# A change to a kernel

A Trainium2 kernel in Tile. Each change is traced through the code before it is run; then its result is given, and at the end why.

## The inputs

From the reference program:

~~~python
D_MODEL = 1024
BATCH = 1
SEQ = 1024
DEPTH = 1
CTX_LEN = 256
GRID_W = 64
ATTN_HEADS = 4
ATTN_HEAD_DIM = 64
ATTN_V_DIM = 2 * ATTN_HEAD_DIM
ATTN_QK_W = ATTN_HEADS * 2 * ATTN_HEAD_DIM
ATTN_V_W = ATTN_HEADS * ATTN_V_DIM
CONV_W = 512
CONV_K = 3
MIX_W = ATTN_V_W + CONV_W
PROJ_W = 2 * ATTN_QK_W + ATTN_V_W + 3 * CONV_W
Q_BLOCK = 128
ROPE_BASE = 10000.0
ROT_AXIS = ATTN_HEAD_DIM // 2
N_EXPERTS = 16
CAP_FACTOR = 2
D_EXPERT = 1024
EPS = 1e-6
kernel_name = "hybrid_diffattn_shortconv_ecmoe_dit"
_drawn_inputs = setup_inputs
def setup_inputs(seed: int = 0) -> dict:
    key = jax.random.key(seed)
    ks = jax.random.split(key, 24)
    f32 = jnp.float32
    nrm = lambda k, shape, s: jax.random.normal(k, shape, f32) * s
    gain = lambda k: 1.0 + 0.05 * jax.random.normal(k, (DEPTH, D_MODEL), f32)
    return {
        "x": nrm(ks[0], (BATCH, SEQ, D_MODEL), 1.0),
        "c": nrm(ks[1], (BATCH, D_MODEL), 1.0),
        "ctx": nrm(ks[2], (BATCH, CTX_LEN, D_MODEL), 1.0),
        "c_ctx": nrm(ks[3], (D_MODEL,), 1.0),
        "w_ada": nrm(ks[4], (DEPTH, D_MODEL, 6 * D_MODEL), 0.5 * D_MODEL ** -0.5),
        "b_ada": nrm(ks[5], (DEPTH, 6 * D_MODEL), 0.01),
        "norm_pre_mix": gain(ks[6]),
        "norm_post_mix": gain(ks[7]),
        "norm_pre_ffn": gain(ks[8]),
        "norm_post_ffn": gain(ks[9]),
        "w_in": nrm(ks[10], (DEPTH, D_MODEL, PROJ_W), D_MODEL ** -0.5),
        "conv_w": nrm(ks[11], (DEPTH, CONV_K, CONV_W), CONV_K ** -0.5),
        "lambda_q1": nrm(ks[12], (DEPTH, ATTN_HEAD_DIM), 0.1),
        "lambda_k1": nrm(ks[13], (DEPTH, ATTN_HEAD_DIM), 0.1),
        "lambda_q2": nrm(ks[14], (DEPTH, ATTN_HEAD_DIM), 0.1),
        "lambda_k2": nrm(ks[15], (DEPTH, ATTN_HEAD_DIM), 0.1),
        "subln_g": 1.0 + 0.05 * jax.random.normal(ks[16], (DEPTH, ATTN_V_DIM), f32),
        "w_out": nrm(ks[17], (DEPTH, MIX_W, D_MODEL), MIX_W ** -0.5),
        "w_router": nrm(ks[18], (DEPTH, D_MODEL, N_EXPERTS), D_MODEL ** -0.5),
        "w_gate": nrm(ks[19], (DEPTH, N_EXPERTS, D_MODEL, D_EXPERT), D_MODEL ** -0.5),
        "w_up": nrm(ks[20], (DEPTH, N_EXPERTS, D_MODEL, D_EXPERT), D_MODEL ** -0.5),
        "w_down": nrm(ks[21], (DEPTH, N_EXPERTS, D_EXPERT, D_MODEL), D_EXPERT ** -0.5),
    }
def setup_inputs(seed=0):
    import zlib
    import numpy as np
    out = dict(_drawn_inputs(seed))
    spreads = {}
    factors = {'norm_post_ffn': 3.813,
     'lambda_q1': 2.726,
     'lambda_q2': 8.0,
     'lambda_k2': 3.059,
     'subln_g': 3.413}
    for name, (base, spread) in spreads.items():
        noise = np.random.default_rng([zlib.crc32(name.encode()), seed]).standard_normal(out[name].shape)
        drawn = base * np.exp(spread * noise) if base else spread * noise
        out[name] = __import__('jax').numpy.asarray(drawn.astype(out[name].dtype))
    for name, factor in factors.items():
        out[name] = (out[name] * factor).astype(out[name].dtype)
    return out
~~~

## The kernel

This version passes the check below. Parts that the changes do not touch are left out, as marked.

~~~python
import math
from collections import deque
from contextlib import ExitStack
import numpy as np
import concourse.bass as bass
import concourse.tile as tile
from concourse import bacc, bass_isa, mybir
from concourse.bass_utils import run_bass_kernel_spmd
F32 = mybir.dt.float32
F32R = mybir.dt.float32r
BF = mybir.dt.bfloat16
I32 = mybir.dt.int32
AF = mybir.ActivationFunctionType
OP = mybir.AluOpType
AX = mybir.AxisListType
PSUM = bass.MemoryType.PSUM
DRAM = bass.MemoryType.DRAM
P = 128
D = 1024
T = 1024
NCTX = 256
NK = T + NCTX
H = 4
E = 16
CAP = 128
KT = 8
EPS = 1e-6
LAM_INIT = 0.8 - 0.6 * math.exp(-0.3 * 0)
SWAP = list(range(16, 32)) + list(range(16))
RAW = 6
KW = 4 * NK
NPA = 22
NPB = 14
NSP = 4
SKEW = 2
# ... lines 36 to 38 left out
FE = (6, 6, 6, 6)
FO = (6, 4, 4, 4)
NFO = 3
def consts():
# ... lines 43 to 51 left out
    cos = np.tile(np.cos(ang).T, (2, 1)).astype(f)
    sin = np.tile((np.sin(ang) * sign).T, (2, 1)).astype(f)
# ... lines 54 to 60 left out
    return {
        "rope": np.ascontiguousarray(np.stack([cos, sin], 1)),
        "ident": np.eye(P, dtype=f),
        "iota": np.tile(np.arange(P, dtype=f), (P, 1)),
# ... lines 65 to 67 left out
def prep(x, c, ctx, c_ctx, w_ada, b_ada, norm_pre_mix, norm_post_mix, norm_pre_ffn,
# ... lines 69 to 71 left out
    A = {}
# ... lines 73 to 78 left out
    A["b2"] = np.tile(a(b_ada)[0, None, :2 * D], (2, 1))
# ... lines 80 to 99 left out
    A.update(consts())
    return {k: np.ascontiguousarray(v) for k, v in A.items()}
def build(tc, nc, I, out, dbg=None):
    V, S, G, PE, SY = nc.vector, nc.scalar, nc.gpsimd, nc.tensor, nc.sync
    dbg = dbg or {}
    EN = mybir.EngineType
    def f(ap):
        return ap.bitcast(F32)
    def split(hi, lo, src):
        S.activation(hi, src, AF.Copy)
        V.tensor_sub(lo, src, f(hi))
    def mm3(ps, wh, wl, mh, ml, first, last):
        PE.matmul(ps, wh, mh, start=first, stop=False)
        PE.matmul(ps, wh, ml, start=False, stop=False)
        PE.matmul(ps, wl, mh, start=False, stop=last)
    es = ExitStack()
    with es:
        es.enter_context(tc.manual_schedule(engines={EN.PE, EN.SP}))
        cp = es.enter_context(tc.tile_pool(name="cp", bufs=1))
        sm = es.enter_context(tc.tile_pool(name="sm", bufs=4))
        dr = es.enter_context(tc.tile_pool(name="dr", bufs=1, space=DRAM))
        pgA = es.enter_context(tc.tile_pool(name="pgA", bufs=NPA))
        psB = es.enter_context(tc.tile_pool(name="psB", bufs=3, space=PSUM))
        def pool(stack, name, bufs=1, **kw):
            return stack.enter_context(tc.tile_pool(name=name, bufs=bufs, reuse_waits="tile", **kw))
        def page(p, name, dt=F32, shape=(P, D)):
            return p.tile(list(shape), dt, name=name, tag="pg")
        def bank(shape, name):
            return psB.tile(list(shape), F32, name=name, tag="b")
        def rsqrt_steps(ss, n, w):
            z = sm.tile([P, 5, w], F32, name=f"nz{w}")
            x, i, y, nh, t = (z[:, k, :] for k in range(5))
            i = i.bitcast(I32)
            V.tensor_scalar(x, ss, 1.0 / n, EPS, op0=OP.mult, op1=OP.add)
            V.tensor_scalar(i, x.bitcast(I32), 1, None, op0=OP.logical_shift_right)
            V.tensor_scalar(y.bitcast(I32), i, -1.0, float(0x5F3759DF), op0=OP.mult, op1=OP.add)
            V.tensor_scalar(nh, x, -0.5, None, op0=OP.mult)
            for _ in range(3):
                yield y
                if w == 1:
                    V.scalar_tensor_tensor(t, y, nh[:, 0:1], y, op0=OP.mult, op1=OP.mult)
                else:
                    V.tensor_mul(t, y, y)
                    V.tensor_mul(t, t, nh)
                V.scalar_tensor_tensor(y, t, 1.5, y, op0=OP.add, op1=OP.mult)
            yield y
        def rsqrt(ss, n, w=1):
            for y in rsqrt_steps(ss, n, w):
                pass
            return y
        qS = [dr.tile([KT, 64, 2, 2, P], F32, name=f"qS{h}") for h in range(H)]
        kS = [dr.tile([P, 2, NK], F32, name=f"kS{h}") for h in range(H)]
        vS = dr.tile([H, P, 2, 10, P], F32, name="vS")
        mS = dr.tile([KT, P, 2, KT, P], F32, name="mS")
        bS = dr.tile([4, 1, D], F32, name="bS")
        xnS = dr.tile([T, D], F32, name="xnS")
        ffS = dr.tile([T, D], F32, name="ffS")
        def const(n, shape, dt=F32, eng=SY):
            t = cp.tile(shape, dt, name=n)
            eng.dma_start(out=t, in_=I[n])
            return t
        cv = const("cv", [P, KT, 2])
        npm = const("npm", [P, KT])
        ident = const("ident", [P, P])
        ones = cp.tile([P, 1], F32, name="ones")
        V.memset(ones, 1.0)
        onesr = cp.tile([P, P], F32R, name="onesr")
        V.tensor_copy(out=onesr, in_=ones.to_broadcast([P, P]))
        onesb = cp.tile([P, P], BF, name="onesb")
        V.memset(onesb, 1.0)
        silu = cp.tile([P, KT, 2], F32, name="silu")
        sg_ = cp.tile([P, KT, 2], F32, name="sgm")
        S.activation(sg_, cv, AF.Exp, scale=-1.0)
        V.tensor_scalar(sg_, sg_, 1.0, None, op0=OP.add)
        V.reciprocal(sg_, sg_)
        V.tensor_mul(silu, cv, sg_)
        aF = cp.tile([P, KT, 2], F32, name="aF")
        shF = cp.tile([P, KT, 2], F32, name="shF")
        xh, xl = [], []
        eP = ExitStack()
        psA = pool(eP, "psA0", 5, space=PSUM)
        def acc(name="acc"):
            return psA.tile([P, 512], F32, name=name, tag="acc")
        e1 = ExitStack()
        xcp = pool(e1, "xcp")
        ch = [xcp.tile([P, NCTX], F32R, name=f"ch{k}") for k in range(KT)]
        cl = [xcp.tile([P, NCTX], F32R, name=f"cl{k}") for k in range(KT)]
        def wblock(cb):
            raw = page(pgA, "wraw", shape=(P, KT, P))
            SY.dma_start(out=raw, in_=I["wF"][cb])
            wh = page(pgA, "wh", F32R, (P, KT, P))
            wl = page(pgA, "wl", F32R, (P, KT, P))
            split(wh, wl, raw)
            return wh, wl
        e0 = ExitStack()
        wap = pool(e0, "wa", 3)
        xp = pool(e0, "xp")
        jp = pool(e0, "jp", 2)
        mrow = jp.tile([2, 2 * D], F32, name="mrow", bufs=1)
        SY.dma_start(out=mrow, in_=I["b2"])
        pm = [acc("pmod") for _ in range(4)]
        for kk in range(KT):
            w = wap.tile([P, 2 * D], F32, name="wa")
            SY.dma_start(out=w, in_=I["wa1"][:, kk, :])
            for q in range(4):
                PE.matmul(pm[q][0:2, :], silu[:, kk, :], w[:, q * 512:q * 512 + 512], start=(kk == 0),
# ... lines 206 to 214 left out
        V.tensor_copy(out=shF, in_=pmT[:, 0])
        V.scalar_tensor_tensor(aF, pmT[:, 1], 1.0, npm[:, :, None].to_broadcast([P, KT, 2]), op0=OP.add, op1=OP.mult)
        for kt in range(KT):
# ... lines 218 to 220 left out
        def load_x(grp):
            w = len(grp)
            ss = sm.tile([P, w], F32, name=f"ssx{w}")
            for j, i in enumerate(grp):
                xt[i] = xp.tile([P, D], F32, name=f"x{i}")
                src = I["x"][i * P:(i + 1) * P, :] if i < 8 else I["ctx"][(i - 8) * P:(i - 7) * P, :]
                SY.dma_start(out=xt[i], in_=src)
                junk = jp.tile([P, D], BF, name="junk")
                S.activation(junk, xt[i], AF.Square, accum_out=ss[:, j:j + 1])
            r = rsqrt(ss, D, w)
            for j, i in enumerate(grp):
                V.tensor_scalar(xt[i], xt[i], r[:, j:j + 1], None, op0=OP.mult)
        def xpose(i0, n, ci, hi, lo, kt):
            ps = bank([P, 512], "pT")
            for j in range(n):
                PE.transpose(out=ps[:, j * P:(j + 1) * P], in_=xt[i0 + j][:, kt * P:(kt + 1) * P], identity=ident)
            w = n * P
            full = jp.tile([P, 512], F32, name="full")
            S.activation(full[:, :w], ps[:, :w], AF.Identity, bias=shF[:, kt, ci:ci + 1], scale=aF[:, kt, ci:ci + 1])
            split(hi, lo, full[:, :w])
        def proj(ps, w, hf):
            sl = slice(hf * 512, hf * 512 + 512)
            for kt in range(KT):
                mm3(ps, w[0][:, kt, :], w[1][:, kt, :], xh[kt][:, sl], xl[kt][:, sl], kt == 0, kt == KT - 1)
# ... lines 245 to 249 left out
        for kt in range(KT):
# ... lines 251 to 253 left out
        for kt in range(4):
            xpose(4, 4, 0, xh[kt][:, 512:1024], xl[kt][:, 512:1024], kt)
        proj(a0[2], wq, 0)
        for kt in range(4, 8):
            xpose(4, 4, 0, xh[kt][:, 512:1024], xl[kt][:, 512:1024], kt)
        proj(a0[1], wk, 1)
        for kt in range(KT):
            xpose(8, 2, 1, ch[kt], cl[kt], kt)
        proj(a0[3], wq, 1)
        for kt in range(KT):
            mm3(a0[4][:, :NCTX], wk[0][:, kt, :], wk[1][:, kt, :], ch[kt], cl[kt], kt == 0, kt == KT - 1)
        e0.close()
        ap = pool(e1, "a1", 2)
        cst = pool(e1, "ropec")
        vp = pool(e1, "wv", 9)
        acp = pool(e1, "acp")
        w5 = wblock(5)
        rope = cst.tile([P, 2, T], F32, name="rope")
        SY.dma_start(out=rope, in_=I["rope"])
        def put(src, hi, lo, scale=None):
            if scale is None:
                split(hi, lo, src)
            else:
                S.activation(hi, src, AF.Copy, scale=scale)
                V.scalar_tensor_tensor(lo, src, scale, f(hi), op0=OP.mult, op1=OP.subtract)
        def rot(ps, c0):
            t1 = ap.tile([P, 512], F32, name="t1")
            t2 = ap.tile([P, 512], F32, name="t2")
            V.tensor_mul(t1, ps, rope[:, 0, c0:c0 + 512])
            V.stream_shuffle(t2, ps, SWAP)
            V.tensor_mul(t2, t2, rope[:, 1, c0:c0 + 512])
            V.tensor_add(t1, t1, t2)
            return t1
        def hilo():
            return ap.tile([P, 512], F32R, name="hi"), ap.tile([P, 512], F32R, name="lo")
        def put_q(h, ps, c0):
            t1 = rot(ps, c0)
            hi, lo = hilo()
            put(t1, hi, lo, 0.125)
            t0 = c0 // P
            for m in range(2):
                a = slice(m * 64, m * 64 + 64)
                for j, x in enumerate((hi, lo)):
                    S.dma_start(out=qS[h][t0:t0 + 4, :, m, j, :].rearrange("t p e -> p t e"),
                                in_=f(x[a, :]).rearrange("p (t e) -> p t e", e=P))
        def put_k(h, src, c0, n):
            hi, lo = hilo()
            put(src, hi[:, :n], lo[:, :n])
            for m in range(2):
                for j, x in enumerate((hi, lo)):
                    S.dma_start(out=kS[h][j * 64:j * 64 + 64, m, c0:c0 + n], in_=f(x[m * 64:m * 64 + 64, :n]))
        for hf in range(2):
            put_k(0, rot(a0[hf], hf * 512), NCTX + hf * 512, 512)
        put_k(0, a0[4][:, :NCTX], 0, NCTX)
        for hf in range(2):
            put_q(0, a0[2 + hf], hf * 512)
        def block(cb, w=None):
            wh, wl = w or wblock(cb)
            h = cb % 4
            for hf in range(2):
                ps = acc()
                c0 = hf * 512
                for kt in range(KT):
                    mm3(ps, wh[:, kt, :], wl[:, kt, :], xh[kt][:, c0:c0 + 512], xl[kt][:, c0:c0 + 512], kt == 0,
                        kt == KT - 1)
                if cb < 4:
                    put_q(h, ps, c0)
                else:
                    put_k(h, rot(ps, c0), NCTX + c0, 512)
            if cb >= 4:
                ps = acc()
                for kt in range(KT):
                    mm3(ps[:, :NCTX], wh[:, kt, :], wl[:, kt, :], ch[kt], cl[kt], kt == 0, kt == KT - 1)
                put_k(h, ps[:, :NCTX], 0, NCTX)
        wvh, wvl = [], []
        for k in range(4):
            raw = vp.tile([P, 2, 512], F32, name="wvraw", tag="wv")
            SY.dma_start(out=raw, in_=I["wV"][:, 2 * k:2 * k + 2, :])
            a = vp.tile([P, 2, 512], F32R, name="wvh", tag="wv")
            b = vp.tile([P, 2, 512], F32R, name="wvl", tag="wv")
            split(a, b, raw)
            wvh += [a[:, 0, :], a[:, 1, :]]
            wvl += [b[:, 0, :], b[:, 1, :]]
# ... lines 337 to 340 left out
        lb = acp.tile([P, 256], F32, name="lb", tag="row")
        la = I["lam"]
        S.dma_start(out=lb, in_=bass.AP(tensor=la.tensor, offset=la.offset, ap=[[0, P], [1, 256]]))
        lp = acp.tile([P, 128], F32, name="lp", tag="w2", bufs=3)
        V.tensor_mul(lp, lb[:, 0:128], lb[:, 128:256])
        ls = cp.tile([P, 2], F32, name="ls")
        V.reduce_sum(ls, lp.rearrange("p (a b) -> p a b", a=2), axis=AX.X)
        S.activation(ls, ls, AF.Exp)
        neglam = cp.tile([P, 1], F32, name="neglam")
        V.tensor_sub(neglam, ls[:, 1:2], ls[:, 0:1])
        V.tensor_scalar(neglam, neglam, LAM_INIT, None, op0=OP.subtract)
        g08 = cp.tile([P, 1], F32, name="g08")
        V.tensor_scalar(g08, late["sg"], 1.0 - LAM_INIT, None, op0=OP.mult)
        for i in range(10):
            ps = acc()
            for kt in range(KT):
                mh, ml, c0 = (ch[kt], cl[kt], i * P) if i < 2 else (xh[kt], xl[kt], (i - 2) * P)
                mm3(ps, mh[:, c0:c0 + P], ml[:, c0:c0 + P], wvh[kt], wvl[kt], kt == 0, kt == KT - 1)
            hi, lo = hilo()
            split(hi, lo, ps)
            for j, t in enumerate((hi, lo)):
                S.dma_start(out=vS[:, :, j, i, :].rearrange("h p e -> p h e"),
                            in_=f(t).rearrange("p (h e) -> p h e", h=H))
        for cb in (1, 6, 2, 7):
            block(cb)
        w3 = wblock(3)
        w12 = wblock(12)
        block(3, w3)
        zero = acp.tile([P, D], F32, name="zero", tag="w2", bufs=3)
        G.memset(zero, 0.0)
        for t in range(KT):
            SY.dma_start(out=ffS[t * P:(t + 1) * P, :], in_=zero)
        e1.close()
        eP.close()
        e3 = ExitStack()
        ep = pool(e3, "ep")
        atp = pool(e3, "atp")
        op_ = pool(e3, "op", 2)
        stk = pool(e3, "stk", 2)
        vhp = pool(e3, "vhp")
        qp_ = pool(e3, "qp", 3)
        cvp = pool(e3, "cvp")
        obp = pool(e3, "obp")
        rwp = pool(e3, "rwp", 3)
        psS = pool(eP, "psS", 1, space=PSUM)
        e3.enter_context(tc.manual_schedule(engines={EN.Activation, EN.DVE, EN.Pool}))
        todo, lazy, sent = deque(), deque(), deque()
        def tick(n=1):
            for _ in range(n):
                if sent:
                    sent.popleft()()
                if todo:
                    todo.popleft()()
                elif lazy:
                    lazy.popleft()()
        def store1(src, blk, t):
            hi = op_.tile([P, 2 * P], F32R, name="shi")
            lo = op_.tile([P, 2 * P], F32R, name="slo")
            split(hi, lo, src)
            sent.append(lambda: [S.dma_start(out=mS[t:t + 2, :, j, blk, :].rearrange("t p e -> p t e"),
                                             in_=f(x).rearrange("p (t e) -> p t e", t=2))
                                 for j, x in enumerate((hi, lo))])
        def store(src, blk, c0):
            for o in range(0, src.shape[-1], 2 * P):
                todo.append(lambda o=o: store1(src[:, o:o + 2 * P], blk, (c0 + o) // P))
        CB = [(12, 16, 8)[kind] + b for b in range(4) for kind in range(3)]
        wraw, wspl, done = {}, {0: w12}, {}
        def wload(i):
            if i < len(CB):
                wraw[i] = page(pgA, "wraw", shape=(P, KT, P))
                SY.dma_start(out=wraw[i], in_=I["wF"][CB[i]])
        def wsplit(i):
            if i < len(CB):
                wspl[i] = page(pgA, "wh", F32R, (P, KT, P)), page(pgA, "wl", F32R, (P, KT, P))
                split(*wspl[i], wraw.pop(i))
                wload(i + 1)
        def conv():
            cw = late["cw"]
            for b in range(4):
                u = cvp.tile([P, T + 2], F32, name="u")
                V.memset(u[:, 0:1], 0.0)
                V.memset(u[:, T + 1:T + 2], 0.0)
                gc = page(pgA, "gc")
                def taps(u=u, gc=gc, b=b):
                    V.tensor_scalar(gc, u[:, 0:T], cw[:, b, 0:1], None, op0=OP.mult)
                def tap(k, u=u, gc=gc, b=b):
                    done[b] = k
                    V.scalar_tensor_tensor(gc, u[:, k:T + k], cw[:, b, k:k + 1], gc, op0=OP.mult, op1=OP.add)
                for kind in range(3):
                    ci = 3 * b + kind
                    while ci not in wspl:
                        tick()
                    wh, wl = wspl.pop(ci)
                    for hf in range(2):
                        c0 = hf * 512
                        sl = slice(c0, c0 + 512)
                        ps = bank([P, 512], "pf")
                        if hf == 0:
                            todo.append(lambda ci=ci: wsplit(ci + 1))
                        for kt in range(KT):
                            first, last = kt == 0, kt == KT - 1
                            PE.matmul(ps, wh[:, kt, :], xh[kt][:, sl], start=first, stop=False)
                            yield
                            PE.matmul(ps, wh[:, kt, :], xl[kt][:, sl], start=False, stop=False)
                            yield
                            PE.matmul(ps, wl[:, kt, :], xh[kt][:, sl], start=False, stop=last)
                            if not last:
                                yield
                        if kind == 0:
                            S.activation(gc[:, sl], ps, AF.Copy)
                        elif kind == 1:
                            V.tensor_mul(u[:, c0 + 1:c0 + 513], ps, gc[:, sl])
                            if hf == 1:
                                todo.append(taps)
                                todo.append(lambda: tap(1))
                                todo.append(lambda: tap(2))
                        else:
                            while done.get(b) != 2:
                                tick()
                            V.tensor_mul(gc[:, sl], ps, gc[:, sl])
                            store(gc[:, sl], 4 + b, c0)
                        yield
        def rows():
            ws = []
            def load(i):
                if i < 4 * KT:
                    ws.append(rwp.tile([P, D], F32, name="wa2", tag="w2"))
                    SY.dma_start(out=ws[i], in_=I["wa2"][i // KT, :, i % KT, :])
            load(0)
            yield
            load(1)
            for v in range(4):
                a = rwp.tile([P, D], F32, name="rowacc", bufs=1)
                G.memset(a, 0.0)
                SY.dma_start(out=a[0:1, :], in_=I["bR"][v])
                for k in range(KT):
                    i = v * KT + k
                    yield
                    if v and k == 0:
                        SY.dma_start(out=bS[v - 1], in_=row[0:1, :])
                    V.scalar_tensor_tensor(a, ws[i], silu[:, k, 0:1], a, op0=OP.mult, op1=OP.add)
                    if k < KT - 1:
                        load(i + 2)
                row = rwp.tile([P, D], F32, name="row", tag="w2")
                G.partition_all_reduce(row, a, P, bass_isa.ReduceOp.add)
                load(v * KT + KT + 1)
            SY.dma_start(out=bS[3], in_=row[0:1, :])
        rowgen = rows()
        woh, wol, worw = [None] * KT, [None] * KT, {}
        st = [dict() for _ in range(KT)]
        def wo_load(kt):
            worw[kt] = page(pgA, "woraw")
            SY.dma_start(out=worw[kt], in_=I["wO"][:, kt, :])
        def wo_split(kt):
            woh[kt], wol[kt] = page(pgA, "woh", F32R), page(pgA, "wol", F32R)
            split(woh[kt], wol[kt], worw.pop(kt))
            if kt + 3 < KT:
                wo_load(kt + 3)
        def load_m(t, p):
            mm = [page(p, "mh", F32R, (P, KT, P)), page(p, "ml", F32R, (P, KT, P))]
            for j in range(2):
                SY.dma_start(out=f(mm[j]), in_=mS[t, :, j])
            st[t]["m"] = mm
        def work():
            yield from conv()
            for kt in range(3):
                wo_load(kt)
            for kt in range(KT):
                lazy.append(lambda kt=kt: wo_split(kt))
            while wol[KT - 1] is None:
                yield "wait"
            load_m(0, pgA)
            for t in range(NFO):
                st[t]["ps"] = page(pgA, "res")
                mh, ml = st[t]["m"]
                for nh in range(2):
                    ps = bank([P, 512], "pf")
                    sl = slice(nh * 512, nh * 512 + 512)
                    for kt in range(KT):
                        first, last = kt == 0, kt == KT - 1
                        PE.matmul(ps, mh[:, kt, :], woh[kt][:, sl], start=first, stop=False)
                        yield
                        PE.matmul(ps, mh[:, kt, :], wol[kt][:, sl], start=False, stop=False)
                        yield
                        PE.matmul(ps, ml[:, kt, :], woh[kt][:, sl], start=False, stop=last)
                        if last:
                            S.activation(st[t]["ps"][:, sl], ps, AF.Copy)
                            if nh:
                                load_m(t + 1, pgA)
                        yield
        filler = work()
        def fill(n):
            for _ in range(n):
                if next(filler, "wait") == "wait":
                    break
        def load_k(h):
            KK = stk.tile([P, 2, NK], F32R, name="KK")
            for m in range(2):
                SY.dma_start(out=f(KK[:, m, :]), in_=kS[h][:, m, :])
            return KK
        def load_q(h, qt):
            q = qp_.tile([P, 2, 2, P], F32R, name="q")
            for r in range(2):
                SY.dma_start(out=f(q[r * 64:r * 64 + 64]), in_=qS[h][qt])
            return q
        def load_v(h):
            vv = vhp.tile([P, 2, 10, P], F32R, name="vv")
            SY.dma_start(out=f(vv), in_=vS[h])
            return vv
        CH = (((0, 512), (512, 512), (1024, 256)), ((0, 256), (256, 512), (768, 512)))
        def scores(q, KK):
            ps = psS.tile([P, 2, NK], F32, name="ps")
            for m in range(2):
                for (k0, n) in CH[m]:
                    for j in range(2):
                        PE.matmul(ps[:, m, k0:k0 + n], q[:, m, j, :], KK[:, m, k0:k0 + n], start=(j == 0),
                                  stop=(j == 1))
            return ps, []
        def maxes(c):
            c[1].extend([ep.tile([P, NK], F32, name="e0", bufs=3), ep.tile([P, P], F32, name="dg", bufs=3),
                     ep.tile([P, NK], F32, name="e1"), sm.tile([P, 2], F32, name="l")])
            for m in range(2):
                c[1].append(sm.tile([P, 1], F32, name=f"nm{m}"))
                V.tensor_reduce(out=c[1][-1], in_=c[0][:, m, :], axis=AX.X, op=OP.max, negate=True)
        def expo(c, m):
            e, l = c[1][2 * m], c[1][3]
            S.activation(e, c[0][:, m, :], AF.Exp, bias=c[1][4 + m], accum_out=l[:, m:m + 1])
        def combine(c):
            e0_, dg, e1_, l = c[1][:4]
            r = sm.tile([P, 2], F32, name="r")
            V.reciprocal(r, l)
            s2 = sm.tile([P, 1], F32, name="s2")
            V.tensor_scalar(s2, r[:, 1:2], l[:, 0:1], neglam[:, 0:1], op0=OP.mult, op1=OP.mult)
            V.tensor_scalar(dg, ident, r[:, 0:1], None, op0=OP.mult)
            S.activation(e1_, e1_, AF.Copy, scale=s2[:, 0:1])
            G.tensor_add(e0_, e0_, e1_)
        at = {}
        GRP = ((0, 4), (4, 4), (8, 2))
        def transp(c, qt, g):
            par = qt % 2
            k0, n = GRP[g]
            if par == 0:
                at[g] = (atp.tile([P, n, 2 * P], F32R, name=f"ath{g}"), atp.tile([P, n, 2 * P], F32R, name=f"atl{g}"))
            hi, lo = at[g]
            ps = bank([P, 4, P], "ptr")
            for j in range(n):
                PE.matmul(ps[:, j, :], c[1][0][:, (k0 + j) * P:(k0 + j + 1) * P], c[1][1], start=True, stop=True)
            sl = slice(par * P, par * P + P)
            return hi[:, :, sl], lo[:, :, sl], ps[:, :n, :]
        def hi(x):
            S.activation(x[0], x[2], AF.Copy)
        def lo(x):
            V.tensor_sub(x[1], x[2], f(x[0]))
        ob = {}
        def av(vv, h, qp):
            po = bank([P, 2 * P], "po")
            for g, (k0, n) in enumerate(GRP):
                hi, lo = at[g]
                for j in range(n):
                    k = k0 + j
                    mm3(po, vv[:, 0, k, :], vv[:, 1, k, :], hi[:, j, :], lo[:, j, :], k == 0, k == 9)
            single = h == H - 1
            if qp == 0 or single:
                tick(len(todo))
                ob["o"] = obp.tile([P, 2 * P], F32, name="o2", bufs=2) if single else obp.tile([P, T], F32, name="o")
                ob["ss"] = sm.tile([P, KT], F32, name="ss8")
                ob["q0"] = qp
            o, ss, q0 = ob["o"], ob["ss"], ob["q0"]
            c = 2 * (qp - q0)
            sl = slice(c * P, (c + 2) * P)
            sq = op_.tile([P, 2 * P], F32, name="sq")
            S.activation(o[:, sl], po, AF.Copy)
            S.activation(sq, po, AF.Square)
            last = qp == 3 or single
            w = c + 2
            nt = {}
            def norm1():
                px = bank([P, 2], "px")
                for j in range(2):
                    PE.matmul(px[:, j:j + 1], sq[:, j * P:j * P + P], ones[:, 0:1], start=True, stop=True)
                V.tensor_copy(out=ss[:, c:c + 2], in_=px)
                nt["g"] = rsqrt_steps(ss[:, 0:w], P, w)
            def newton():
                nt["r"] = next(nt["g"])
            def norm2(c0):
                n = min(4, w - c0)
                pr = bank([P, 4 * P], "pr")
                for j in range(n):
                    PE.transpose(out=pr[:, j * P:j * P + P],
                                 in_=nt["r"][:, c0 + j:c0 + j + 1].to_broadcast([P, P]), identity=ident)
                s_ = slice(c0 * P, (c0 + n) * P)
                V.scalar_tensor_tensor(o[:, s_], o[:, s_], g08[:, 0:1], pr[:, :n * P], op0=OP.mult, op1=OP.mult)
                store(o[:, s_], h, (2 * q0 + c0) * P)
            return [norm1] + ([newton] * 4 + [lambda c0=c0: norm2(c0) for c0 in range(0, w, 4)] if last else [])
        seq = [(h, qt) for h in range(H) for qt in range(8)]
        N = len(seq)
        KK = {0: load_k(0)}
        qq = [load_q(*seq[i]) for i in range(3)]
        VV = {0: load_v(0)}
        fill(F00)
        wload(1)
        next(rowgen)
        cs = []
        for i in range(2):
            cs.append(scores(qq[i], KK[0]))
            maxes(cs[i])
            expo(cs[i], 0)
            expo(cs[i], 1)
            fill(F0)
            combine(cs[i])
            tick()
            next(rowgen)
            next(rowgen)
            fill(F1 * i)
        steps = []
        def step():
            if steps:
                steps.pop(0)()
        for i, (h, qt) in enumerate(seq):
            j = i + 2
            odd = qt % 2
            FI = FO if odd else FE
            c = None
            if j < N:
                c = scores(qq[j], KK[seq[j][0]])
                cs.append(c)
            x0 = transp(cs[i], qt, 0)
            x1 = transp(cs[i], qt, 1)
            if c:
                maxes(c)
            hi(x0)
            hi(x1)
            if j + 1 < N:
                qq.append(load_q(*seq[j + 1]))
            if qt == 4 and h + 1 < H:
                KK[h + 1] = load_k(h + 1)
            if c:
                expo(c, 0)
            lo(x0)
            lo(x1)
            fill(FI[0])
            x2 = transp(cs[i], qt, 2)
            hi(x2)
            lo(x2)
            if c:
                expo(c, 1)
            next(rowgen, None)
            step()
            if odd:
                new = av(VV[h], h, qt // 2)
                if qt == 7 and h + 1 < H:
                    VV[h + 1] = load_v(h + 1)
            step()
            fill(FI[1])
            step()
            if c:
                combine(c)
            tick()
            fill(FI[2])
            step()
            if lazy or len(todo) > 3:
                tick()
            step()
            fill(FI[3])
            step()
            step()
            tick()
            if odd:
                steps = new
            cs[i] = None
        while steps:
            fill(6)
            step()
        tick(len(todo) + len(lazy) + 1)
        tick()
        for _ in rowgen:
            pass
        for _ in filler:
            pass
        e3.close()
        eP.close()
        rp = pool(es, "rp")
        hp = pool(es, "hp", 9)
        e4 = ExitStack()
        pgB = pool(e4, "pgB", NPB)
        psO = pool(e4, "psO", 2, space=PSUM)
        bc = {}
        NROW = {"G1": 0, "A2": 1, "G2": 2}
        for v, n in enumerate(("G1", "S2", "A2", "G2")):
            bc[n] = page(hp if n == "G2" else pgB, "bc" + n)
            src = bS[v]
            SY.dma_start(out=bc[n], in_=bass.AP(tensor=src.tensor, offset=src.offset, ap=[[0, P], [1, D]]))
            if n in NROW:
                nb = page(pgA, "nb")
                src = I["nrow"][NROW[n]]
                SY.dma_start(out=nb, in_=bass.AP(tensor=src.tensor, offset=src.offset, ap=[[0, P], [1, D]]))
                V.scalar_tensor_tensor(bc[n], bc[n], 1.0 if n == "A2" else 0.0, nb, op0=OP.add, op1=OP.mult)
        hT = [None] * KT
        aff = rp.tile([P, KT, E], F32, name="aff")
        affT = page(pgB, "affT", shape=(E, T))
        def load_x2(t):
            xr = page(hp, "xr")
            SY.dma_start(out=xr, in_=I["x"][t * P:(t + 1) * P, :])
            st[t]["x"] = xr
        def oproj(t, nh):
            if nh == 0:
                st[t]["ps"] = psO.tile([P, D], F32, name="po4")
            ps = st[t]["ps"]
            mh, ml = st[t]["m"]
            sl = slice(nh * 512, nh * 512 + 512)
            for kt in range(KT):
                mm3(ps[:, sl], mh[:, kt, :], ml[:, kt, :], woh[kt][:, sl], wol[kt][:, sl], kt == 0, kt == KT - 1)
        def post(t):
            ts = slice(t * P, t * P + P)
            ps = st[t]["ps"]
            m = page(pgB, "m4")
            ss = sm.tile([P, 1], F32, name="ss")
# ... lines 758 to 762 left out
            ss = sm.tile([P, 1], F32, name="ss")
# ... lines 764 to 772 left out
        def xtr(t):
            xT = page(pgB, "xT4", shape=(P, KT, P))
            for g in range(2):
                pp = bank([P, 4, P], "pt4")
                for j in range(4):
                    PE.transpose(out=pp[:, j, :], in_=st[t]["xn"][:, (4 * g + j) * P:(4 * g + j + 1) * P],
                                 identity=ident)
                S.activation(xT[:, 4 * g:4 * g + 4, :], pp, AF.Copy)
            st[t]["xT"] = xT
        def router(t):
            pl = bank([P, E], "pl")
            for kt in range(KT):
                PE.matmul(pl, st[t]["xT"][:, kt, :], late["wr"][:, kt, :], start=(kt == 0), stop=(kt == KT - 1))
            nm = sm.tile([P, 1], F32, name="rmx")
            V.tensor_reduce(out=nm, in_=pl, axis=AX.X, op=OP.max, negate=True)
            sx = sm.tile([P, 1], F32, name="rsx")
            ex = sm.tile([P, E], F32, name="rex")
            S.activation(ex, pl, AF.Exp, bias=nm[:, 0:1], accum_out=sx)
            V.reciprocal(sx, sx)
            V.tensor_scalar(aff[:, t, :], ex, sx[:, 0:1], None, op0=OP.mult)
        def afft(t):
            pq = bank([E, P], "pq")
            PE.transpose(out=pq, in_=aff[:, t, :], identity=ident)
            V.tensor_copy(out=affT[:, t * P:(t + 1) * P], in_=pq)
# ... lines 797 to 801 left out
        xq, rq, aq = deque(range(NFO)), deque(), deque()
        def step():
            if aq:
                afft(aq.popleft())
            if rq:
                aq.append(rq.popleft())
                router(aq[-1])
            if xq:
                rq.append(xq.popleft())
                xtr(rq[-1])
# ... lines 812 to 827 left out
        thr = rp.tile([P, E], F32, name="thr")
        pos = rp.tile([P, KT, E], F32, name="pos")
        tokb = rp.tile([P, KT, E, 5], BF, name="tokb")
        e5 = e4
        kp = pool(e5, "kp")
        m8 = kp.tile([E, 8], F32, name="m8")
# ... lines 834 to 839 left out
        V.tensor_copy(out=thr, in_=pth)
        thb = thr[:, None, :].to_broadcast([P, KT, E])
        ge = kp.tile([P, KT, 2, E], BF, name="ge")
        V.tensor_tensor(out=ge[:, :, 0, :], in0=aff, in1=thb, op=OP.is_gt)
        V.tensor_tensor(out=ge[:, :, 1, :], in0=aff, in1=thb, op=OP.is_equal)
# ... lines 845 to 854 left out
        ng = kp.tile([P, E], F32, name="ng")
        V.tensor_copy(out=ng, in_=pn)
        pc = kp.tile([P, KT, 2, E], F32, name="pc")
        V.tensor_copy(out=pc, in_=pp.rearrange("p k (a e) -> p k a e", a=2))
        BIG = 4096.0
        V.tensor_add(pc[:, :, 1, :], pc[:, :, 1, :], ng[:, None, :].to_broadcast([P, KT, E]))
        V.tensor_scalar(pc, pc, BIG, None, op0=OP.subtract)
        V.tensor_mul(pc, pc, ge)
        V.tensor_add(pos, pc[:, :, 0, :], pc[:, :, 1, :])
        V.tensor_scalar(pos, pos, BIG, None, op0=OP.add)
        V.tensor_copy(out=tokb[:, :, :, 0:2], in_=late["tok"][:, :, None, :].to_broadcast([P, KT, E, 2]))
        rest = kp.tile([P, KT, E], F32, name="rest")
        V.tensor_copy(out=tokb[:, :, :, 2], in_=aff)
        V.tensor_sub(rest, aff, tokb[:, :, :, 2])
        V.tensor_copy(out=tokb[:, :, :, 3], in_=rest)
        V.tensor_sub(rest, rest, tokb[:, :, :, 3])
        V.tensor_copy(out=tokb[:, :, :, 4], in_=rest)
# ... lines 872 to 876 left out
        def eacc(name):
            return psE.tile([P, 512], F32, name=name, tag="acc")
        def route(e):
            oh = x1.tile([P, KT, P], BF, name="oh")
# ... lines 881 to 885 left out
            s = sm.tile([P, 5], F32, name="slot")
            V.tensor_copy(out=s, in_=pi)
            idx = sm.tile([P, 1], I32, name="idx")
            V.tensor_add(idx, s[:, 0:1], s[:, 1:2])
            g = sm.tile([P, 1], F32, name="g")
            V.tensor_add(g, s[:, 2:3], s[:, 3:4])
            V.tensor_add(g, g, s[:, 4:5])
            xs = x1.tile([P, D], F32, name="xs")
            G.indirect_dma_start(out=xs, out_offset=None, in_=xnS[:, :],
                                 in_offset=bass.IndirectOffsetOnAxis(ap=idx[:, :1], axis=0))
            return idx, g, xs, s
        def tsplit(src, k0, hi, lo):
            pp = bank([P, 4, P], "ptt")
            for j in range(4):
                PE.transpose(out=pp[:, j, :], in_=src[:, j * P:(j + 1) * P], identity=ident)
            split(hi[:, k0:k0 + 4, :], lo[:, k0:k0 + 4, :], pp)
        def chunk(e, c):
            r = []
            for q in range(4):
                raw = page(pgA, "raw", shape=(P, 2, 512))
                SY.dma_start(out=raw, in_=I["we"][e, c, :, 2 * q:2 * q + 2, :])
                hi = spl.tile([P, 2, 512], F32R, name="whi")
                lo = spl.tile([P, 2, 512], F32R, name="wlo")
                split(hi, lo, raw)
                r.append((hi, lo))
            return r
        def prod(ps, xh_, xl_, w):
            for kt in range(KT):
                hi, lo = w[kt // 2]
                mm3(ps, xh_[:, kt, :], xl_[:, kt, :], hi[:, kt % 2, :], lo[:, kt % 2, :], kt == 0, kt == KT - 1)
        def xsplit(xs):
            hi, lo = x1.tile([P, KT, P], F32R, name="xsh"), x1.tile([P, KT, P], F32R, name="xsl")
            for k in range(2):
                tsplit(xs[:, k * 512:k * 512 + 512], 4 * k, hi, lo)
            return hi, lo
        def glu(hg, hu):
            a = x1.tile([P, 512], F32, name="act", bufs=2)
            S.activation(a, hg, AF.Silu)
            V.tensor_mul(a, a, hu)
            return a
        cur = route(0)
        xh_, xl_ = xsplit(cur[2])
        for e in range(E):
            idx, g = cur[:2]
            ach, acl = x1.tile([P, KT, P], F32R, name="ach"), x1.tile([P, KT, P], F32R, name="acl")
# ... lines 931 to 953 left out
            if e + 1 < E:
                y = x1.tile([P, D], F32, name="y")
# ... lines 956 to 968 left out
        V.tensor_copy(out=identr, in_=ident)
# ... lines 970 to 976 left out
        tt = sm.tile([P, KT], F32, name="tt")
# ... lines 978 to 983 left out
        for t in range(KT):
            ps = psF.tile([P, D], F32, name="pff")
# ... lines 986 to 992 left out
            ss = sm.tile([P, 1], F32, name="ss")
# ... lines 994 to 999 left out
def kernel(**inputs):
    A = prep(**inputs)
    nc = bacc.Bacc("TRN2", target_bir_lowering=False, num_devices=1)
    I = {k: nc.dram_tensor("in_" + k, v.shape, mybir.dt.from_np(v.dtype), kind="ExternalInput").ap()
         for k, v in A.items()}
    out = nc.dram_tensor("out_y", (T, D), F32, kind="ExternalOutput").ap()
    with tile.TileContext(nc) as tc:
        build(tc, nc, I, out)
    r = run_bass_kernel_spmd(nc, [{"in_" + k: v for k, v in A.items()}], core_ids=[0])
    return r.results[0]["out_y"].reshape(1, T, D)
~~~

## The check

Each version is built for the chip and then run in the instruction-level simulator with its race detector on. The run must end, and the outputs must be finite and agree with the reference within bounds. A version can fail by a data race, a semaphore race, a deadlock, NaN or inf, wrong values, a read of memory that it has not written, or a refusal by the build. The simulator fills memory that was never written with NaN and refuses most reads of bytes that still belong to an earlier tile. Tile gives a tile its slot at its first write; tiles of one tag take their slots in the order in which the code first writes them, while other ready work may be reordered; a deadlock over slots is found when the kernel is built. The race detector takes semaphore waits and drains, with what follows from them, as order. Queue order serves between TensorE's matmuls and transposes, except in the row-tile case below; on another engine it does not order a compute instruction's write after an earlier compute instruction's read, whatever the distance. It also counts as data races, when nothing orders them, two engines on one PSUM bank and 32-partition quadrant, reads included; two matmuls from different row tiles of one tiling mode into one bank and quadrant; and two Pool instructions in which different Q7 cores both read or both write the same 16 partitions, the cores being counted from each operand's start partition. A wait on an engine's compute instruction covers its earlier compute instructions. Most reads of SBUF or PSUM bytes last written under another tensor's name are refused, padding included.

## Change 1, to the kernel above

~~~diff
--- before.py
+++ after.py
@@ -105,9 +105,9 @@
     EN = mybir.EngineType
     def f(ap):
         return ap.bitcast(F32)
-    def split(hi, lo, src):
+    def split(hi, lo, src, eng=V):
         S.activation(hi, src, AF.Copy)
-        V.tensor_sub(lo, src, f(hi))
+        eng.tensor_sub(lo, src, f(hi))
     def mm3(ps, wh, wl, mh, ml, first, last):
         PE.matmul(ps, wh, mh, start=first, stop=False)
         PE.matmul(ps, wh, ml, start=False, stop=False)
@@ -147,7 +147,7 @@
             for y in rsqrt_steps(ss, n, w):
                 pass
             return y
-        qS = [dr.tile([KT, 64, 2, 2, P], F32, name=f"qS{h}") for h in range(H)]
+        qS = [dr.tile([KT, P, 2, P], F32, name=f"qS{h}") for h in range(H)]
         kS = [dr.tile([P, 2, NK], F32, name=f"kS{h}") for h in range(H)]
         vS = dr.tile([H, P, 2, 10, P], F32, name="vS")
         mS = dr.tile([KT, P, 2, KT, P], F32, name="mS")
@@ -285,23 +285,19 @@
             V.tensor_add(t1, t1, t2)
             return t1
         def hilo():
-            return ap.tile([P, 512], F32R, name="hi"), ap.tile([P, 512], F32R, name="lo")
+            hl = ap.tile([P, 2, 512], F32R, name="hl")
+            return hl, hl[:, 0, :], hl[:, 1, :]
         def put_q(h, ps, c0):
             t1 = rot(ps, c0)
-            hi, lo = hilo()
+            hl, hi, lo = hilo()
             put(t1, hi, lo, 0.125)
             t0 = c0 // P
-            for m in range(2):
-                a = slice(m * 64, m * 64 + 64)
-                for j, x in enumerate((hi, lo)):
-                    S.dma_start(out=qS[h][t0:t0 + 4, :, m, j, :].rearrange("t p e -> p t e"),
-                                in_=f(x[a, :]).rearrange("p (t e) -> p t e", e=P))
+            S.dma_start(out=qS[h][t0:t0 + 4].rearrange("t p j e -> p j t e"),
+                        in_=f(hl).rearrange("p j (t e) -> p j t e", e=P))
         def put_k(h, src, c0, n):
-            hi, lo = hilo()
+            hl, hi, lo = hilo()
             put(src, hi[:, :n], lo[:, :n])
-            for m in range(2):
-                for j, x in enumerate((hi, lo)):
-                    S.dma_start(out=kS[h][j * 64:j * 64 + 64, m, c0:c0 + n], in_=f(x[m * 64:m * 64 + 64, :n]))
+            S.dma_start(out=kS[h][:, :, c0:c0 + n], in_=f(hl[:, :, :n]))
         for hf in range(2):
             put_k(0, rot(a0[hf], hf * 512), NCTX + hf * 512, 512)
         put_k(0, a0[4][:, :NCTX], 0, NCTX)
@@ -356,11 +352,11 @@
             for kt in range(KT):
                 mh, ml, c0 = (ch[kt], cl[kt], i * P) if i < 2 else (xh[kt], xl[kt], (i - 2) * P)
                 mm3(ps, mh[:, c0:c0 + P], ml[:, c0:c0 + P], wvh[kt], wvl[kt], kt == 0, kt == KT - 1)
-            hi, lo = hilo()
+            hl, hi, lo = hilo()
             split(hi, lo, ps)
-            for j, t in enumerate((hi, lo)):
+            for j in range(2):
                 S.dma_start(out=vS[:, :, j, i, :].rearrange("h p e -> p h e"),
-                            in_=f(t).rearrange("p (h e) -> p h e", h=H))
+                            in_=f(hl[:, j, :]).rearrange("p (h e) -> p h e", h=H))
         for cb in (1, 6, 2, 7):
             block(cb)
         w3 = wblock(3)
@@ -380,8 +376,8 @@
         vhp = pool(e3, "vhp")
         qp_ = pool(e3, "qp", 3)
         cvp = pool(e3, "cvp")
-        obp = pool(e3, "obp")
-        rwp = pool(e3, "rwp", 3)
+        obp = pool(e3, "obp", 6)
+        rwp = pool(e3, "rwp", 2)
         psS = pool(eP, "psS", 1, space=PSUM)
         e3.enter_context(tc.manual_schedule(engines={EN.Activation, EN.DVE, EN.Pool}))
         todo, lazy, sent = deque(), deque(), deque()
@@ -394,12 +390,11 @@
                 elif lazy:
                     lazy.popleft()()
         def store1(src, blk, t):
-            hi = op_.tile([P, 2 * P], F32R, name="shi")
-            lo = op_.tile([P, 2 * P], F32R, name="slo")
-            split(hi, lo, src)
-            sent.append(lambda: [S.dma_start(out=mS[t:t + 2, :, j, blk, :].rearrange("t p e -> p t e"),
-                                             in_=f(x).rearrange("p (t e) -> p t e", t=2))
-                                 for j, x in enumerate((hi, lo))])
+            hl = op_.tile([P, 2, 2 * P], F32R, name="hl2", bufs=4)
+            split(hl[:, 0, :], hl[:, 1, :], src)
+            sent.append(lambda: [SY.dma_start(out=mS[t:t + 2, :, j, blk, :].rearrange("t p e -> p t e"),
+                                              in_=f(hl[:, j, :]).rearrange("p (t e) -> p t e", t=2))
+                                 for j in range(2)])
         def store(src, blk, c0):
             for o in range(0, src.shape[-1], 2 * P):
                 todo.append(lambda o=o: store1(src[:, o:o + 2 * P], blk, (c0 + o) // P))
@@ -412,7 +407,7 @@
         def wsplit(i):
             if i < len(CB):
                 wspl[i] = page(pgA, "wh", F32R, (P, KT, P)), page(pgA, "wl", F32R, (P, KT, P))
-                split(*wspl[i], wraw.pop(i))
+                split(*wspl[i], wraw.pop(i), G)
                 wload(i + 1)
         def conv():
             cw = late["cw"]
@@ -467,8 +462,6 @@
                     ws.append(rwp.tile([P, D], F32, name="wa2", tag="w2"))
                     SY.dma_start(out=ws[i], in_=I["wa2"][i // KT, :, i % KT, :])
             load(0)
-            yield
-            load(1)
             for v in range(4):
                 a = rwp.tile([P, D], F32, name="rowacc", bufs=1)
                 G.memset(a, 0.0)
@@ -480,10 +473,10 @@
                         SY.dma_start(out=bS[v - 1], in_=row[0:1, :])
                     V.scalar_tensor_tensor(a, ws[i], silu[:, k, 0:1], a, op0=OP.mult, op1=OP.add)
                     if k < KT - 1:
-                        load(i + 2)
+                        load(i + 1)
                 row = rwp.tile([P, D], F32, name="row", tag="w2")
                 G.partition_all_reduce(row, a, P, bass_isa.ReduceOp.add)
-                load(v * KT + KT + 1)
+                load(v * KT + KT)
             SY.dma_start(out=bS[3], in_=row[0:1, :])
         rowgen = rows()
         woh, wol, worw = [None] * KT, [None] * KT, {}
@@ -493,7 +486,7 @@
             SY.dma_start(out=worw[kt], in_=I["wO"][:, kt, :])
         def wo_split(kt):
             woh[kt], wol[kt] = page(pgA, "woh", F32R), page(pgA, "wol", F32R)
-            split(woh[kt], wol[kt], worw.pop(kt))
+            split(woh[kt], wol[kt], worw.pop(kt), G)
             if kt + 3 < KT:
                 wo_load(kt + 3)
         def load_m(t, p):
@@ -536,12 +529,13 @@
         def load_k(h):
             KK = stk.tile([P, 2, NK], F32R, name="KK")
             for m in range(2):
-                SY.dma_start(out=f(KK[:, m, :]), in_=kS[h][:, m, :])
+                for j in range(2):
+                    SY.dma_start(out=f(KK[j * 64:j * 64 + 64, m, :]), in_=kS[h][m * 64:m * 64 + 64, j, :])
             return KK
         def load_q(h, qt):
             q = qp_.tile([P, 2, 2, P], F32R, name="q")
             for r in range(2):
-                SY.dma_start(out=f(q[r * 64:r * 64 + 64]), in_=qS[h][qt])
+                SY.dma_start(out=f(q[r * 64:r * 64 + 64]), in_=qS[h][qt].rearrange("(m p) j e -> p m j e", m=2))
             return q
         def load_v(h):
             vv = vhp.tile([P, 2, 10, P], F32R, name="vv")
@@ -601,15 +595,14 @@
                     mm3(po, vv[:, 0, k, :], vv[:, 1, k, :], hi[:, j, :], lo[:, j, :], k == 0, k == 9)
             single = h == H - 1
             if qp == 0 or single:
-                tick(len(todo))
-                ob["o"] = obp.tile([P, 2 * P], F32, name="o2", bufs=2) if single else obp.tile([P, T], F32, name="o")
+                ob["o"] = []
                 ob["ss"] = sm.tile([P, KT], F32, name="ss8")
                 ob["q0"] = qp
-            o, ss, q0 = ob["o"], ob["ss"], ob["q0"]
+            os_, ss, q0 = ob["o"], ob["ss"], ob["q0"]
             c = 2 * (qp - q0)
-            sl = slice(c * P, (c + 2) * P)
+            os_.append(obp.tile([P, 2 * P], F32, name="o"))
             sq = op_.tile([P, 2 * P], F32, name="sq")
-            S.activation(o[:, sl], po, AF.Copy)
+            S.activation(os_[-1], po, AF.Copy)
             S.activation(sq, po, AF.Square)
             last = qp == 3 or single
             w = c + 2
@@ -628,18 +621,19 @@
                 for j in range(n):
                     PE.transpose(out=pr[:, j * P:j * P + P],
                                  in_=nt["r"][:, c0 + j:c0 + j + 1].to_broadcast([P, P]), identity=ident)
-                s_ = slice(c0 * P, (c0 + n) * P)
-                V.scalar_tensor_tensor(o[:, s_], o[:, s_], g08[:, 0:1], pr[:, :n * P], op0=OP.mult, op1=OP.mult)
-                store(o[:, s_], h, (2 * q0 + c0) * P)
+                for k in range(0, n, 2):
+                    o = os_[(c0 + k) // 2]
+                    V.scalar_tensor_tensor(o, o, g08[:, 0:1], pr[:, k * P:(k + 2) * P], op0=OP.mult, op1=OP.mult)
+                    store(o, h, (2 * q0 + c0 + k) * P)
             return [norm1] + ([newton] * 4 + [lambda c0=c0: norm2(c0) for c0 in range(0, w, 4)] if last else [])
         seq = [(h, qt) for h in range(H) for qt in range(8)]
         N = len(seq)
         KK = {0: load_k(0)}
         qq = [load_q(*seq[i]) for i in range(3)]
         VV = {0: load_v(0)}
+        next(rowgen)
         fill(F00)
         wload(1)
-        next(rowgen)
         cs = []
         for i in range(2):
             cs.append(scores(qq[i], KK[0]))
@@ -690,7 +684,6 @@
                 new = av(VV[h], h, qt // 2)
                 if qt == 7 and h + 1 < H:
                     VV[h + 1] = load_v(h + 1)
-            step()
             fill(FI[1])
             step()
             if c:
@@ -700,9 +693,7 @@
             step()
             if lazy or len(todo) > 3:
                 tick()
-            step()
             fill(FI[3])
-            step()
             step()
             tick()
             if odd:
~~~

### Trace

1. Hunks, in the diff's order.
- `split` gains `eng`, the engine of the `tensor_sub`.
- `qS[h]` becomes `[KT, P, 2, P]`.
- `hilo` returns one tile `hl` `[P,2,512]`; `put_q` and `put_k` store with one DMA each; `kS` is now indexed `[m*64+p, j]`.
- The `vS` store reads `hl[:, j, :]`.
- `obp` goes to 6 bufs, `rwp` to 2 (tag `w2`).
- `store1`: one tile `hl2`, 4 bufs, DMAs into `mS` moved from `S` to `SY`.
- `wsplit` subtracts on `G`.
- `rows`: one `yield` removed, prefetch distance 1.
- `wo_split` subtracts on `G`.
- `load_k` and `load_q` reindex their DRAM sources.
- `av`: `tick(len(todo))` removed, one `o` tile `[P,256]` per call; `norm2` works per tile.
- `next(rowgen)` moves ahead of `fill(F00)`.
- `step()` calls per trip fall from 7 to 4.

Lines 36 to 38 (`F00`, `F0`, `F1`), the allocation of `xh`/`xl` and the `load_m` calls for t ≥ 4 are left out.

2. Do q and k reach TensorE in the old layout? `put_k` writes `kS[m*64+p, j, c]` from `hl[m*64+p, j, c]`. `load_k` sets `KK[j*64+p, m]` from `kS[m*64+p, j]`, the old content. `put_q` writes `qS[t, m*64+p, j, e]`, and `"(m p) j e -> p m j e"` gives `q[r*64+p, m, j, e]`, which is what `q[:, m, j, :]` in `scores` expects. For the context, `n` = 256: `put` writes `hi[:, :n]` and `lo[:, :n]`, and the DMA reads `hl[:, :, :n]`, only written bytes. Columns 0–255, 256–767 and 768–1279 cover `NK`.

3. Is the `put_q` DMA well formed? Both sides are `[128, 2, 4, 128]`, the partition is dim 0 on the SBUF side, runs are 512 B, and each destination element is named once. As written it carries four dims (DRAM steps 256, 128, 32768, 1); on a limit of dims the Trainium skill does not say. No printed line faults it, and it remains a residual risk.

4. Are the `G` operands legal? `wraw`, `worw` and the hi/lo tiles are `pgA` pages, all SBUF. The `split` calls whose source is PSUM (`split(hi, lo, ps)`, `tsplit`, and the one in `put` for the context) keep the default `V`. All operands start at partition 0 with 128 partitions, as do the Pool neighbours `G.tensor_add(e0_, …)` and `G.memset(a, 0.0)`, so each core keeps its own 16 partitions, and the new instructions share no tile with `partition_all_reduce`. On a float32r output from GpSimd the Trainium skill does not say; this is a second residual risk.

5. Do two `w2` slots suffice? `ws[0]` takes slot A. At k=0 the multiply reads `ws[0]`, then `load(1)` takes B. At k=1 `load(2)` takes A, whose reader is already written in the code. At k=7 `ws[7]` is in B and is read; `row` takes A; `load(8)` takes B. For v=1, k=0: `SY.dma_start(out=bS[v - 1], in_=row[0:1, :])` precedes `load(9)`, which needs A, so the release comes first on SP's program. At v=3 `load(32)` is cut by `i < 4 * KT`. The generator has 32 yields and the unguarded `next(rowgen)` calls number 5. Every slot wait points backwards.

6. Are steps lost at `steps = new`? The list is replaced at the end of each odd trip, so 8 `step()` calls lie between replacements. The longest list is 1 + 4 + 2 = 7 (w = 8); for head 3 it is 6. Steps 6 and 7 now run after the next `av`, which rebinds `ob`. The closures hold `os_`, `ss`, `q0`, `h` as locals of their own call, and `ob["o"] = []` makes a new list. `norm1` is step 1, so `sq` (2 bufs) is read before the next `av`. `norm2(4)` uses `os_[2]`, `os_[3]` with `pr` columns 0–255 and 256–511, and stores at token tiles 4 and 6. For head 3, w = 2, `os_[0]` goes to tile `2*q0`. The indices match the old slices.

7. Does the missing flush stall `o`? Head 0 takes tiles 0–3, i=9 takes tile 4, i=11 tile 5, and i=13 needs tile 0 released. Its `store1` enters `todo` at i=9, and at least 8 ticks run before `av` at i=13. `conv` adds 10 items per 144 yields, about 7 trips, and the heads add 4 per 8 trips: about 2 a trip against 2 ticks, with a third under `len(todo) > 3`. The queue stays short and first-in first-out, so tile 0 is consumed in time; i=15, 21 and 29 follow the same count. `hl2` has 4 slots, and each `sent` entry leaves on the next tick.

8. Can the delay overfill `pgA`? The old `gc` is held until its stores pop. `wsplit(ci + 1)` is queued behind those stores, so a delayed `gc` also delays the two new pages. A backlog therefore does not raise the peak of live pages.

9. Can `load_m` read `mS` before head 3 writes block 3? `load_m(0)` waits on `wol[KT - 1]`, and `lazy` pops only when `todo` is empty. In the passing version the DMA for tokens 0–1 left at the first tick of i=27. At most 13 ordinary ticks after `conv` ended can fall up to that point: 3 `conv` stores, 1 of head 2, 1 of head 3, 8 `lazy`; the flush absorbed three more. Now `norm2` is step 6, in i=27; `store1` pops at tick 1 and the DMA leaves at tick 2. Before tick 1 there are 15 items for at most 12 ticks, so at least 3 `lazy` entries remain and `wol[7]` appears no earlier than tick 1 of i=28. `load_m(2)` comes 96 yields later, while only 12 + 18 + 24 + 18 = 72 remain in the loop, and its data left in i=29. After the loop `tick(len(todo) + len(lazy) + 1)` sends tokens 6–7. Each write precedes its read in the code, so Tile places the wait.

10. Space per partition. `obp` 4 + 2 KiB becomes 6 × 1 KiB. `rwp` drops 4 KiB. `op_` goes from 4 × 1 KiB to 4 × 2 KiB, up 4 KiB. `hl` is 2 × 4 KiB, equal to before. The net change is zero. In PSUM, `pr` and `px` are still consumed inside their own step, after `lo(x2)`, so tag `b` needs no fourth bank.

11. Weighing. No traced path ends in a fault: layouts agree, slot waits point backwards, no step is dropped. The riskiest new access is `load_m(0, pgA)` against the delayed `mS` store on `SY`, closed by `while wol[KT - 1] is None` together with the priority of `todo` in `tick`. What remains is a possible refusal at build of the four-dim `put_q` DMA or of the float32r output on GpSimd, neither shown by a printed line. The forecast is a pass.

Verdict before the run: it passes the check (chance of passing: 62 in 100).

### Result

The version passed the check.

## Why change 1 passed

A near version deadlocked:

~~~text
DeadlockException: Deadlock detected!
Tile o_3021 (needed by I-3024, InstActivation from kernel.py::610) is waiting for a slot of tag 'o' (without tag= or offset=, a tile's tag is its name) of pool 'obp' (bufs=1); all of that tag's slots are held by o_2137.
Tile pr_3059 (needed by I-3060, InstMatmult from kernel.py::627) is waiting for a slot of tag 'b' of pool 'psB' (bufs=3); all of that tag's slots are held by pf_2904, pf_3056, po_2984.
If the tiles on a line above must be live at the same time, raise bufs= for their tag or give some of them another tag.
  line 1001, in kernel: with tile.TileContext(nc) as tc:
~~~

From that version to this one (the hunks that bear on the fault; 9 others are left out):

~~~diff
--- before.py
+++ after.py
@@ -381,5 +377,5 @@
         qp_ = pool(e3, "qp", 3)
         cvp = pool(e3, "cvp")
-        obp = pool(e3, "obp")
+        obp = pool(e3, "obp", 6)
         rwp = pool(e3, "rwp", 2)
         psS = pool(eP, "psS", 1, space=PSUM)
@@ -600,13 +596,12 @@
             single = h == H - 1
             if qp == 0 or single:
-                tick(len(todo))
-                ob["o"] = obp.tile([P, 2 * P], F32, name="o2", bufs=2) if single else obp.tile([P, T], F32, name="o")
+                ob["o"] = []
                 ob["ss"] = sm.tile([P, KT], F32, name="ss8")
                 ob["q0"] = qp
-            o, ss, q0 = ob["o"], ob["ss"], ob["q0"]
+            os_, ss, q0 = ob["o"], ob["ss"], ob["q0"]
             c = 2 * (qp - q0)
-            sl = slice(c * P, (c + 2) * P)
+            os_.append(obp.tile([P, 2 * P], F32, name="o"))
             sq = op_.tile([P, 2 * P], F32, name="sq")
-            S.activation(o[:, sl], po, AF.Copy)
+            S.activation(os_[-1], po, AF.Copy)
             S.activation(sq, po, AF.Square)
             last = qp == 3 or single
@@ -627,7 +622,8 @@
                     PE.transpose(out=pr[:, j * P:j * P + P],
                                  in_=nt["r"][:, c0 + j:c0 + j + 1].to_broadcast([P, P]), identity=ident)
-                s_ = slice(c0 * P, (c0 + n) * P)
-                V.scalar_tensor_tensor(o[:, s_], o[:, s_], g08[:, 0:1], pr[:, :n * P], op0=OP.mult, op1=OP.mult)
-                store(o[:, s_], h, (2 * q0 + c0) * P)
+                for k in range(0, n, 2):
+                    o = os_[(c0 + k) // 2]
+                    V.scalar_tensor_tensor(o, o, g08[:, 0:1], pr[:, k * P:(k + 2) * P], op0=OP.mult, op1=OP.mult)
+                    store(o, h, (2 * q0 + c0 + k) * P)
             return [norm1] + ([newton] * 4 + [lambda c0=c0: norm2(c0) for c0 in range(0, w, 4)] if last else [])
         seq = [(h, qt) for h in range(H) for qt in range(8)]
~~~

The tightest place is tag `o`. With four `step()` calls a trip, head 0's seven steps run four in i=8 and one before `av` in i=9. Both `norm2` calls therefore follow the next head's first write of `o`.

The near version has one `[P, T]` tile and bufs=1. Its `step()` calls are not printed, but the message numbers a `norm2` transpose (I-3060, line 627) after the waiting copy (I-3024, line 610). `o_3021` waits for `o_2137`, likely head 1 on head 0. The old tile's last readers, `norm2` and in `store1` the `S.activation(hi, src, AF.Copy)` and the `tensor_sub` of `split`, stand later in the code. `tick(len(todo))` cannot issue stores that a later `norm2` has yet to queue. The stalled copy likely keeps `po_2984` live, so `pr_3059` finds all three `b` banks taken. In the original kernel all seven steps ran in i=8, and the flush issued the remaining stores first.

The rule comes from the message: tiles live together need a slot each. The Trainium skill, "PSUM — Partial Sum Buffer", adds that ScalarE's queue is strict FIFO.

Here `os_.append(obp.tile([P, 2 * P], F32, name="o"))` with `pool(e3, "obp", 6)` gives i=9 a fifth slot and i=11 a sixth. The first reuse, at i=13, comes at least eight ticks after head 0's first stores enter `todo`. Five slots: not run. The deadlock was found at build and gave no program.

The trace in hindsight. Steps 6 and 7 decided it, and their counts hold (7 steps, 8 calls, 8 ticks). Step 11 ranked `load_m(0, pgA)` riskiest, while the near version failed on tag `o`.

Step 8 is false in part: "`wsplit(ci + 1)` is queued behind those stores". The one appended at `hf == 0` of kind 2 precedes both `store(gc[:, sl], 4 + b, c0)` calls; only the next block's come behind them. That step counted no `pgA` pages.

Step 9 rested on the left-out `F00`, `F0`, `F1`, bounded by inference from the passing kernel.

The result settles steps 3 and 4 for the build and simulator: the four-dim `put_q` DMA and the float32r output on `G` are accepted. On a chip: not run.

To carry over. When a change thins out the calls that drain deferred work under a manual schedule, find where each tile's last reader now stands against the next first write of its tag. Count the tiles live at that write against `bufs`.
